# A change to a kernel

A Trainium2 kernel in Tile for eight cores. Each change is traced through the code before it is run; then its result is given, and at the end why.

## The inputs

From the reference program:

~~~python
D_MODEL = 1024
BATCH = 1
SEQ = 512
DEPTH = 1
D_RNN = D_MODEL
RNN_BLOCKS = 8
RNN_BLOCK_W = D_RNN // RNN_BLOCKS
CONV_RNN = 4
RG_LRU_C = 8.0
DIFF_HEADS = 4
DIFF_HEAD_DIM = 64
DIFF_QK = DIFF_HEADS * 2 * DIFF_HEAD_DIM
DIFF_WIDTH = DIFF_HEADS * 2 * DIFF_HEAD_DIM
FOX_HEADS = 8
FOX_HEAD_DIM = 64
FOX_WIDTH = FOX_HEADS * FOX_HEAD_DIM
N_BUCKETS = 32
MAX_EXACT = N_BUCKETS // 2
MAX_DISTANCE = 128
Q_BLOCK = 128
D_FF = ((8 * D_MODEL // 3 + 127) // 128) * 128
CONV_FFN = 3
N_BRANCH = 3
EPS = 1e-6
IN_WIDTHS = (D_RNN, D_RNN, DIFF_QK, DIFF_QK, DIFF_WIDTH, FOX_WIDTH, FOX_WIDTH, FOX_WIDTH, FOX_HEADS, N_BRANCH * D_MODEL)
N_IN = int(sum(IN_WIDTHS))
IN_SPLITS = tuple(int(v) for v in np.cumsum(IN_WIDTHS)[:-1])
kernel_name = "hybrid_rglru_diffattn_fox_gated_trunk"
~~~

The reference program's inputs, by name, type and shape, before any split over the cores:

~~~text
x: bfloat16 [1, 512, 1024]
norm1_g: bfloat16 [1, 1024]
w_in: bfloat16 [1, 1024, 8200]
rnn_conv_w: bfloat16 [1, 4, 1024]
rnn_conv_b: bfloat16 [1, 1024]
rg_w_r: bfloat16 [1, 8, 128, 128]
rg_b_r: bfloat16 [1, 1024]
rg_w_i: bfloat16 [1, 8, 128, 128]
rg_b_i: bfloat16 [1, 1024]
rg_a: bfloat16 [1, 1024]
diff_lq1: bfloat16 [1, 64]
diff_lk1: bfloat16 [1, 64]
diff_lq2: bfloat16 [1, 64]
diff_lk2: bfloat16 [1, 64]
diff_subln_g: bfloat16 [1, 128]
rel_bias: bfloat16 [32, 4]
fox_b_f: bfloat16 [1, 8]
gate_b: bfloat16 [1, 3, 1024]
w_br_rnn: bfloat16 [1, 1024, 1024]
w_br_diff: bfloat16 [1, 512, 1024]
w_br_fox: bfloat16 [1, 512, 1024]
w_out: bfloat16 [1, 1024, 1024]
norm2_g: bfloat16 [1, 1024]
ffn_up: bfloat16 [1, 1024, 5632]
ffn_conv_w: bfloat16 [1, 3, 5632]
ffn_conv_b: bfloat16 [1, 5632]
ffn_down: bfloat16 [1, 2816, 1024]
final_g: bfloat16 [1024]
~~~

## The kernel

This version passes the check below.

~~~python
import math
import numpy as np
import ml_dtypes
import concourse.bass as bass
import concourse.tile as tile
from concourse import mybir
BF = mybir.dt.bfloat16
F32 = mybir.dt.float32
HF = mybir.dt.float16
A = mybir.AluOpType
AF = mybir.ActivationFunctionType
AX = mybir.AxisListType
C8 = ("core_a", "core_b", "hbm")
NEG = -1.0e30
LNEXP = "natural_log_exp_and_others"
TANHEXP = "exp_and_others"
def input_shard_spec():
    return {
        "rnn_conv_w": (None, None, C8),
        "rnn_conv_b": (None, C8),
        "rg_w_r": (None, C8, None, None),
        "rg_b_r": (None, C8),
        "rg_w_i": (None, C8, None, None),
        "rg_b_i": (None, C8),
        "rg_a": (None, C8),
        "rel_bias": (None, ("core_a", "core_b")),
        "fox_b_f": (None, C8),
        "gate_b": (None, None, C8),
        "norm2_g": (None, C8),
        "final_g": (C8,),
        "w_br_rnn": (None, None, C8),
        "w_br_diff": (None, None, C8),
        "w_br_fox": (None, None, C8),
        "w_out": (None, None, C8),
        "ffn_down": (None, None, C8),
    }
def _bucket(n):
    if n < 16:
        return n
    v = 16 + int(np.float32(np.log(np.float32(n) / np.float32(16.0))) / np.float32(math.log(8.0)) * np.float32(16.0))
    return min(v, 31)
def _consts():
    i = np.arange(128)
    ident = (i[:, None] == i[None, :]).astype(np.float32)
    anti = (i[:, None] + i[None, :] == 127).astype(np.float32)
    mask = np.where(i[None, :] > i[:, None], NEG, 0.0).astype(np.float32)
    tri = (i[:, None] <= i[None, :]).astype(np.float32)
    pack = np.concatenate([ident, anti, mask, tri], axis=1).astype(ml_dtypes.bfloat16)
    oh = np.zeros((33, 768), np.float32)
    for y in range(767):
        d = 511 - y
        if d < 0:
            oh[32, y] = 1.0
        else:
            oh[_bucket(d), y] = 1.0
    return pack, oh.astype(ml_dtypes.bfloat16)
def kernel(tc, ins, outs):
    nc = tc.nc
    out = outs[0]
    ins = {k: v[tuple(slice(None) for _ in v.shape)] for k, v in ins.items()}
    pack, oh = _consts()
    pack_d = nc.inline_tensor(pack, name="cpack")
    oh_d = nc.inline_tensor(oh, name="coh")
    u_d = nc.dram_tensor("u_scratch", [1, 768], BF)
    NH = 2
    W = 512 // NH
    TH = 4 // NH
    LAM0 = 0.8 - 0.6 * math.exp(0.0)
    ROWS = [(0, 128), (128, 128), (256, 96)]
    with tc.sbuf_pool(name="const", bufs=1) as cp, tc.sbuf_pool(name="wts", bufs=1) as wp, \
            tc.sbuf_pool(name="act", bufs=1) as ap_, tc.sbuf_pool(name="recv", bufs=1) as rp, \
            tc.sbuf_pool(name="tmp", bufs=2) as tp, tc.psum_pool(name="ps", bufs=1) as pp, \
            tc.manual_schedule(engines={mybir.EngineType.PE, mybir.EngineType.Activation, mybir.EngineType.Pool, mybir.EngineType.DVE}):
        x_t = [ap_.tile([128, 1024], BF, name=f"x_t{t}", tag=f"row{t}") for t in range(4)]
        xs = ins["x"][0].rearrange("(t p) c -> p t c", p=128)
        cpk = cp.tile([128, 4, 128], BF, name="cpk")
        mhalf = cp.tile([128, 8], F32, name="mhalf")
        nc.vector.memset(mhalf[:], -0.5)
        for t in (0, 1, 3):
            nc.sync.dma_start(out=x_t[t][:], in_=xs[:, t, :])
        nc.scalar.dma_start(out=cpk[:], in_=pack_d[:, :].rearrange("p (a b) -> p a b", a=4))
        nc.scalar.dma_start(out=x_t[2][:], in_=xs[:, 2, :])
        nc.scalar.preload_act_table_set(LNEXP)
        relc = cp.tile([33, 1], BF, name="relc")
        nc.vector.memset(relc[32:33, :], NEG)
        nc.sync.dma_start(out=relc[0:32, :], in_=ins["rel_bias"])
        oh_sb = cp.tile([33, 768], BF, name="oh_sb")
        nc.sync.dma_start(out=oh_sb[:], in_=oh_d[:, :])
        NP = 12
        prow = cp.tile([NP, 128], BF, name="prow")
        g1row = cp.tile([8, 128], BF, name="g1row")
        nc.gpsimd.dma_start(out=g1row[:], in_=ins["norm1_g"][0].rearrange("(a b) -> a b", b=128))
        nc.gpsimd.dma_start(out=prow[0:1, :], in_=ins["rg_a"])
        nc.gpsimd.dma_start(out=prow[1:5, :], in_=ins["rnn_conv_w"][0])
        nc.gpsimd.dma_start(out=prow[5:6, :], in_=ins["rnn_conv_b"])
        nc.gpsimd.dma_start(out=prow[6:7, :], in_=ins["rg_b_r"])
        nc.gpsimd.dma_start(out=prow[7:8, :], in_=ins["rg_b_i"])
        nc.gpsimd.dma_start(out=prow[8:11, :], in_=ins["gate_b"][0])
        nc.gpsimd.dma_start(out=prow[11:12, :], in_=ins["diff_subln_g"])
        pid = nc.partition_id()
        BUFS = {"mm": 2, "s": 2, "t": 2, "o": 2}
        def psum(tag, shape=(128, 512), dt=F32):
            return pp.tile(list(shape), dt, name=tag, tag=tag, bufs=BUFS[tag])
        def mm_ps(shape=(128, 512)):
            return psum("mm", shape)
        yr_all = [rp.tile([128, 8, 256], HF, name=f"yr_all{c}") for c in range(2)]
        yd_all = [rp.tile([128, 8, 128], HF, name=f"yd_all{c}") for c in range(2)]
        yf_all = [rp.tile([64, 8, 256], HF, name=f"yf_all{c}") for c in range(2)]
        m_all = [rp.tile([128, 8, W], BF, name=f"m_all{c}") for c in range(NH)]
        x1_all = [rp.tile([128, 8, W], BF, name=f"x1_all{c}") for c in range(NH)]
        ss_all = [rp.tile([128, 8, TH], F32, name=f"ss_all{c}") for c in range(NH)]
        h_all = [[rp.tile([ROWS[j][1], 8, W], BF, name=f"h_all{c}_{j}") for j in range(3)] for c in range(NH)]
        x2_all = [rp.tile([128, 8, 128], BF, name=f"x2_all{t}") for t in range(4)]
        ss3_all = [rp.tile([128, 8, 1], F32, name=f"ss3_all{t}") for t in range(4)]
        shared = [*yr_all, *yd_all, *yf_all, *m_all, *x1_all, *ss_all, *[t for l in h_all for t in l], *x2_all, *ss3_all]
        with tc.collective(replica_groups=[list(range(8))], shared_outs=[t[:] for t in shared], sems=NH * 9 + 8) as cc:
            sem_i = [0]
            def ag(dst, src, pat="R p f -> S p R f"):
                k = sem_i[0]
                sem_i[0] += 1
                inc = cc.remote_dma_broadcast_einops(dst, src, remote_sem=cc.sems[k], repeat=pat)
                cc.wait_inc(cc.sems[k], inc, acquire=[dst])
            ident, anti, maskn, tri = (cpk[:, i, :] for i in range(4))
            w_in = ins["w_in"][0]
            def wslice(dst, src, off, n):
                nc.sync.dma_start(out=dst, in_=src[:, bass.ds(off, n)].rearrange("(k p) c -> p k c", p=128))
            def wtile(name, n=128, tag=None):
                return wp.tile([128, 8, n], BF, name=name, tag=tag or name)
            ident16 = cp.tile([128, 128], HF, name="ident16")
            onesb = cp.tile([128, 128], BF, name="onesb")
            nc.vector.memset(onesb[:], 1.0)
            wz = ap_.tile([128, 512], BF, name="wz", tag="kT")
            nc.vector.memset(wz[:], 0.0)
            onesf = cp.tile([128, 128], F32, name="onesf")
            nc.vector.memset(onesf[:], 1.0)
            ccol = ap_.tile([128, 4, 128], HF, name="ccol")
            nc.vector.memset(ccol[:], 0.0)
            qz = [ap_.tile([128, 256], HF, name=f"qz{c}") for c in range(2)]
            for c in range(2):
                nc.vector.memset(qz[c][:], 0.0)
            xp = ap_.tile([128, 515], HF, name="xp")
            nc.vector.memset(xp[:, 0:3], 0.0)
            qaug = ap_.tile([128, 512], HF, name="qaug")
            kaug = ap_.tile([128, 512], HF, name="kaug")
            nc.vector.memset(qaug[:], 0.0)
            for i in range(3):
                wps = psum("o", (128, 512))
                nc.tensor.matmul(wps[:], lhsT=onesb[:], rhs=wz[:], start=True, stop=True)
            ss = ap_.tile([128, 4], F32, name="ss")
            rstd = ap_.tile([128, 4], F32, name="rstd")
            diag = ap_.tile([128, 4, 128], HF, name="diag")
            hT = [ap_.tile([128, 2, 512], HF, name=f"hT{i}") for i in range(4)]
            rb = ap_.tile([128, 512], HF, name="rb")
            ssb = ap_.tile([128, 4], F32, name="ssb")
            junk = [ap_.tile([128, 1024], BF, name="junk", tag=f"a{k}") for k in ("v", "2")]
            def stat(t):
                nc.scalar.activation(junk[0][:, 0:512], x_t[t][:, 0:512], AF.Square, scale=1.0 / 32, accum_out=ss[:, t:t + 1])
                nc.vector.scalar_tensor_tensor(junk[1][:, 0:512], x_t[t][:, 512:1024], 1.0 / 1024, x_t[t][:, 512:1024], A.mult, A.mult, accum_out=ssb[:, t:t + 1])
            def rstd1(h):
                h2 = slice(2 * h, 2 * h + 2)
                nc.vector.scalar_tensor_tensor(ss[:, h2], ss[:, h2], 1e-6, ssb[:, h2], A.add, A.add)
                nc.gpsimd.tensor_tensor(rstd[:, h2], ss[:, h2], mhalf[:, 0:2], A.pow)
            def mkdiag(t):
                nc.vector.tensor_scalar(diag[:, t, :], ident, rstd[:, t:t + 1], None, A.mult)
            def raw_t(t, pss):
                for kp in range(4):
                    for k2 in range(2):
                        kd = kp * 2 + k2
                        nc.tensor.transpose(pss[kp][:, k2, (t % 2) * 128:(t % 2 + 1) * 128], x_t[t][:, kd * 128:(kd + 1) * 128], ident)
            def raw_evac(hh_, pss, kps):
                for kp in kps:
                    dst = hT[kp][:, :, hh_ * 256:(hh_ + 1) * 256]
                    if kp % 2 == 0:
                        nc.vector.tensor_tensor(dst, pss[kp][:], g1[:, 2 * kp:2 * kp + 2].unsqueeze(2).to_broadcast([128, 2, 256]), A.mult)
                    else:
                        for k2 in range(2):
                            kd = 2 * kp + k2
                            nc.scalar.activation(dst[:, k2, :], pss[kp][:, k2, :], AF.Copy, scale=g1[:, kd:kd + 1])
            g1 = cp.tile([128, 8], F32, name="g1")
            stat(0)
            stat(1)
            rstd1(0)
            h0 = [psum(tag, (128, 2, 256), BF) for tag in ("mm", "s", "mm", "s")]
            raw_t(0, h0)
            gps = psum("t", (128, 8), BF)
            nc.tensor.transpose(gps[:], g1row[:], ident[0:8, 0:8])
            nc.vector.tensor_copy(g1[:], gps[:])
            raw_t(1, h0)
            raw_evac(0, h0, range(4))
            h1 = [psum(tag, (128, 2, 256), BF) for tag in ("t", "t", "o", "o")]
            raw_t(2, h1)
            raw_t(3, h1)
            stat(2)
            raw_evac(1, h1, range(4))
            stat(3)
            u_sb = cp.tile([1, 768], BF, name="u_sb")
            for lo, n in ((0, 512), (512, 256)):
                ups_ = psum("s", (1, n))
                nc.tensor.matmul(ups_[:], lhsT=relc[:], rhs=oh_sb[:, lo:lo + n], start=True, stop=True)
                nc.scalar.activation(u_sb[:, lo:lo + n], ups_[:], AF.Copy)
            def ls_a(e, zz):
                nc.vector.scalar_tensor_tensor(e, zz, -1.0, zz, A.mult, A.min)
                nc.scalar.activation(e, e, AF.Exp)
            def ls_b(e):
                nc.scalar.activation(e, e, AF.Ln, bias=1.0)
            def ls_c(dst, e, zz):
                nc.vector.scalar_tensor_tensor(dst, zz, 0.0, e, A.min, A.subtract)
            pps = psum("t", (128, NP), BF)
            nc.tensor.transpose(pps[:], prow[:], ident[0:NP, 0:NP])
            pc = cp.tile([128, NP], F32, name="pc")
            nc.vector.tensor_copy(pc[:], pps[:])
            cw, cb = pc[:, 1:5], pc[:, 5:6]
            nc.vector.tensor_copy(ident16[:], ident)
            ident16 = ident16[:]
            mkdiag(0)
            mkdiag(1)
            rstd1(1)
            lnh = cp.tile([128, 1], F32, name="lnh")
            nc.gpsimd.memset(lnh[:], math.log(0.5))
            cdiag = cp.tile([128, 4, 128], HF, name="cdiag")
            for j in range(4):
                nc.vector.tensor_scalar(cdiag[:, j, :], ident, cw[:, j:j + 1], None, A.mult)
            z = ap_.tile([128, 4], F32, name="z")
            lsa = cp.tile([128, 1], F32, name="lsa")
            lse1 = cp.tile([128, 1], F32, name="lse1")
            ls_a(lse1[:], pc[:, 0:1])
            ls_b(lse1[:])
            mkdiag(2)
            mkdiag(3)
            pch = cp.tile([128, 5], F32, name="pch")
            nc.vector.tensor_scalar(pch[:], pc[:, 6:11], 0.5, None, A.mult)
            sgl = cp.tile([128, 1], F32, name="sgl")
            nc.vector.tensor_scalar(sgl[:], pc[:, 11:12], 1.0 - LAM0, None, A.mult)
            ls_c(lsa[:], lse1[:], pc[:, 0:1])
            sp4 = cp.tile([128, 2], F32, name="sp4")
            nc.vector.tensor_scalar(sp4[:, 0:1], lsa[:], 4.0, None, A.mult)
            nc.vector.tensor_scalar(sp4[:, 1:2], lsa[:], 8.0, None, A.mult)
            w_xr, w_v, w_dk, w_dq, w_fqk, w_gr = wtile("w_xr"), wtile("w_v", 193), wtile("w_dk"), wtile("w_dq"), wtile("w_fqk"), wtile("w_gr")
            w_g = wp.tile([128, 8, 3, 128], BF, name="w_g")
            wslice(w_xr[:], w_in, pid * 128, 128)
            wslice(w_v[:, :, 192:193], w_in, pid + 5120, 1)
            wslice(w_v[:, :, 0:128], w_in, (pid // 2) * 128 + 3072, 128)
            wslice(w_v[:, :, 128:192], w_in, pid * 64 + 4608, 64)
            bf_c = cp.tile([128, 1], BF, name="bf_c")
            nc.sync.dma_start(out=bf_c[:], in_=ins["fox_b_f"].to_broadcast([128, 1]))
            wslice(w_dk[:], w_in, (pid // 2) * 128 + 2560, 128)
            wr = wp.tile([128, 2, 128], BF, name="wr")
            nc.sync.dma_start(out=wr[:, 0, :], in_=ins["rg_w_r"][0, 0])
            nc.sync.dma_start(out=wr[:, 1, :], in_=ins["rg_w_i"][0, 0])
            wslice(w_dq[:], w_in, (pid // 2) * 128 + 2048, 128)
            nc.sync.dma_start(out=u_d[:, :], in_=u_sb[:])
            fprow = cp.tile([4, 2, 352], BF, name="fprow")
            nc.sync.dma_start(out=fprow[0:3], in_=ins["ffn_conv_w"][0].rearrange("j (g c) -> j g c", g=2)[:, :, bass.ds(pid * 352, 352)])
            nc.sync.dma_start(out=fprow[3:4], in_=ins["ffn_conv_b"].rearrange("j (g c) -> j g c", g=2)[:, :, bass.ds(pid * 352, 352)])
            prow2 = cp.tile([2, 128], BF, name="prow2")
            nc.sync.dma_start(out=prow2[0:1, :], in_=ins["norm2_g"])
            nc.sync.dma_start(out=prow2[1:2, :], in_=ins["final_g"].unsqueeze(0))
            wslice(w_fqk[:, :, 0:64], w_in, pid * 64 + 3584, 64)
            wslice(w_fqk[:, :, 64:128], w_in, pid * 64 + 4096, 64)
            hank = cp.tile([128, 512], BF, name="hank")
            hsrc = u_d[0, bass.ds(128 - (pid % 2) * 128, 640)]
            nc.sync.dma_start(out=hank[:], in_=bass.AP(hsrc.tensor, hsrc.offset, [[1, 128], [1, 512]]))
            wslice(w_gr[:], w_in, pid * 128 + 1024, 128)
            for b in range(3):
                wslice(w_g[:, :, b, :], w_in, pid * 128 + (5128 + 1024 * b), 128)
            lqk = cp.tile([128, 4, 64], BF, name="lqk")
            for i, n in enumerate(("diff_lq1", "diff_lk1", "diff_lq2", "diff_lk2")):
                nc.gpsimd.dma_start(out=lqk[:, i, :], in_=ins[n].to_broadcast([128, 64]))
            nc.gpsimd.memset(qaug[64:65, :], -1.0)
            nc.gpsimd.memset(qaug[96:97, :], -1.0)
            trif = cp.tile([128, 128], F32, name="trif")
            nc.gpsimd.tensor_copy(trif[:], tri)
            ups = [ap_.tile([128, 2, 514], HF, name=f"up{j}") for j in range(3)]
            for u in ups:
                nc.gpsimd.memset(u[:, :, 0:2], 0.0)
            def proj(w, ps, ks=range(8), rhs=None):
                for kd in ks:
                    nc.tensor.matmul(ps, lhsT=w[:, kd, :], rhs=(hn(kd) if rhs is None else rhs(kd)), start=(kd == 0), stop=(kd == 7))
            hN = [ap_.tile([128, 2, 512], HF, name=f"hN{i}", tag=f"row{i}") for i in range(4)]
            def norm_h(i):
                nc.vector.tensor_tensor(hN[i][:], hT[i][:], rb[:].unsqueeze(1).to_broadcast([128, 2, 512]), A.mult)
            def hn(kd, sl=slice(None)):
                return hN[kd // 2][:, kd % 2, sl]
            vv = ap_.tile([128, 4, 192], HF, name="vv")
            def vproj(t, tag):
                ps = psum(tag, (128, 193))
                for kd in range(8):
                    nc.tensor.matmul(ps[:], lhsT=hT[kd // 2][:, kd % 2, t * 128:(t + 1) * 128], rhs=w_v[:, kd, :], start=(kd == 0), stop=(kd == 7))
                return ps
            def v_evac(t, ps):
                nc.scalar.activation(vv[:, t, :], ps[:, 0:192], AF.Copy, scale=rstd[:, t:t + 1])
            def z_evac(t, ps):
                nc.vector.scalar_tensor_tensor(z[:, t:t + 1], ps[:, 192:193], rstd[:, t:t + 1], bf_c[:, 0:1], A.mult, A.add)
            fpc = cp.tile([128, 6, 4], F32, name="fpc")
            fdiag = ap_.tile([128, 3, 3, 128], HF, name="fdiag")
            pc2 = cp.tile([128, 2], F32, name="pc2")
            g2c, fgc = pc2[:, 0:1], pc2[:, 1:2]
            gd = cp.tile([128, 128], BF, name="gd")
            def prep_ffn():
                p2s = psum("s", (128, 2), BF)
                nc.tensor.transpose(p2s[:], prow2[:], ident[0:2, 0:2])
                nc.vector.tensor_copy(pc2[:], p2s[:])
                fps = psum("s", (128, 6, 4), BF)
                for g in range(2):
                    for j, (o_, n) in enumerate(ROWS):
                        nc.tensor.transpose(fps[0:n, g * 3 + j, :], fprow[:, g, o_:o_ + n], ident[0:4, 0:4])
                nc.gpsimd.memset(fpc[:], 0.0)
                for g in range(2):
                    nc.vector.tensor_copy(fpc[:, 3 * g:3 * g + 2, :], fps[:, 3 * g:3 * g + 2, :])
                    nc.vector.tensor_copy(fpc[0:96, 3 * g + 2, :], fps[0:96, 3 * g + 2, :])
                for j in range(3):
                    for i in range(3):
                        nc.gpsimd.tensor_scalar(fdiag[:, j, i, :], ident, fpc[:, j, i:i + 1], None, A.mult)
            def prep_fg():
                nc.gpsimd.tensor_scalar(gd[:], ident, fgc, None, A.mult)
            xr_ps = mm_ps()
            proj(w_xr, xr_ps[:], rhs=lambda kd: hT[kd // 2][:, kd % 2, :])
            v0 = vproj(0, "s")
            v_evac(0, v0)
            rps_ = psum("o")
            for t in range(4):
                nc.tensor.matmul(rps_[:, t * 128:(t + 1) * 128], lhsT=onesb[:], rhs=diag[:, t, :], start=True, stop=True)
            nc.vector.tensor_copy(rb[:], rps_[:])
            nc.vector.tensor_tensor(xp[:, 3:515], xr_ps[:], rb[:], A.mult)
            z_evac(0, v0)
            v1 = vproj(1, "t")
            v_evac(1, v1)
            z_evac(1, v1)
            nc.scalar.preload_act_table_set(TANHEXP)
            norm_h(0)
            v2 = vproj(2, "s")
            v_evac(2, v2)
            z_evac(2, v2)
            ps = mm_ps()
            for j in range(4):
                nc.tensor.matmul(ps[:], lhsT=cdiag[:, j, :], rhs=xp[:, j:j + 512], start=(j == 0), stop=(j == 3))
            xcb = ap_.tile([128, 512], HF, name="xcb")
            nc.scalar.activation(xcb[:], ps[:], AF.Identity, bias=cb)
            norm_h(1)
            v3 = vproj(3, "t")
            z_evac(3, v3)
            lsg = ap_.tile([128, 4], F32, name="lsg")
            lse4 = ap_.tile([128, 4], F32, name="lse4")
            nc.vector.scalar_tensor_tensor(lse4[:], z[:], -1.0, z[:], A.mult, A.min)
            norm_h(2)
            tri_t = []
            for i in range(2):
                ps = psum("o")
                nc.tensor.matmul(ps[:], lhsT=wr[:, i, :], rhs=xcb[:], start=True, stop=True)
                tt = ap_.tile([128, 512], F32, name=f"tgate{i}", tag=f"tgate{i}")
                nc.scalar.activation(tt[:], ps[:], AF.Tanh, scale=0.5, bias=pch[:, i:i + 1])
                tri_t.append(tt)
            tr, ti = tri_t
            v_evac(3, v3)
            nc.scalar.preload_act_table_set(LNEXP)
            av = ap_.tile([128, 512], F32, name="av", tag="av")
            a2 = ap_.tile([128, 512], F32, name="a2", tag="a2")
            nc.scalar.activation(lse4[:], lse4[:], AF.Exp)
            nc.scalar.activation(lse4[:], lse4[:], AF.Ln, bias=1.0)
            nc.scalar.activation(a2[:], tr[:], AF.Exp, scale=sp4[:, 1:2], bias=sp4[:, 1:2])
            norm_h(3)
            kT = ap_.tile([128, 512], HF, name="kT", tag="kT")
            ps = mm_ps()
            proj(w_dk, ps[:], rhs=lambda kd: hT[kd // 2][:, kd % 2, :])
            nc.vector.tensor_tensor(kT[:], ps[:], rb[:], A.mult)
            ls_c(lsg[:], lse4[:], z[:])
            nc.vector.tensor_scalar(a2[:], a2[:], 1.0 - 2.0 ** -24, None, A.min)
            ps = mm_ps((128, 256))
            half_pe = pid % 2
            proj(w_dq, ps[:], rhs=lambda kd: hn(kd).rearrange("p (a b i) -> p a b i", a=2, b=2)[:, :, bass.ds(half_pe, 1), :].rearrange("p a b i -> p a (b i)"))
            nc.vector.tensor_scalar(qz[0][0:64, :], ps[0:64, :], 0.125, None, A.mult)
            nc.scalar.activation(qz[1][64:128, :], ps[64:128, :], AF.Copy, scale=0.125)
            cps = psum("t", (128, 4))
            nc.tensor.matmul(cps[:], lhsT=trif[:], rhs=lsg[:], start=True, stop=False)
            for t in range(3):
                nc.tensor.matmul(cps[:, t + 1:4], lhsT=onesf[:], rhs=lsg[:, t:t + 1].to_broadcast([128, 3 - t]), start=False, stop=(t == 2))
            nc.vector.tensor_copy(ccol[:, :, 64:65], cps[:].unsqueeze(2))
            nc.vector.tensor_tensor(ccol[:, :, 96:97], cps[:].unsqueeze(2), ccol[:, :, 64:65], A.subtract)
            def unit_s(L, score):
                s = psum("s", (128, L))
                score(s)
                nm = tp.tile([128, 1], F32, name="nm", bufs=4)
                nc.vector.tensor_reduce(nm[:], s[:], AX.X, A.max, negate=True)
                p = tp.tile([128, 512], HF, name="p", bufs=4)
                l = tp.tile([128, 1], F32, name="l", bufs=4)
                nc.scalar.activation(p[:, 0:L], s[:], AF.Exp, bias=nm[:], accum_out=l[:])
                return p, l
            def unit_r(u):
                rl = tp.tile([128, 1], F32, name="rl", bufs=4)
                nc.vector.reciprocal(rl[:], u[1][:])
                return u[0], rl
            def unit_t(L, p, rhs, dt, act):
                pt_ps = psum("t", (128, L), dt)
                for b in range(L // 128):
                    if dt == HF:
                        nc.tensor.transpose(pt_ps[:, b * 128:(b + 1) * 128], p[:, b * 128:(b + 1) * 128], rhs)
                    else:
                        nc.tensor.matmul(pt_ps[:, b * 128:(b + 1) * 128], lhsT=p[:, b * 128:(b + 1) * 128], rhs=rhs, start=True, stop=True)
                pt = tp.tile([128, 512], HF, name="pt", bufs=3)
                if act:
                    nc.scalar.activation(pt[:, 0:L], pt_ps[:], AF.Copy)
                else:
                    nc.vector.tensor_copy(pt[:, 0:L], pt_ps[:])
                return pt
            def d_s(a, c):
                L = 256 if a == 0 else 512
                off = 256 if a == 0 else 0
                def score(s):
                    nc.tensor.matmul(s[:], lhsT=qz[c][:, a * 128:(a + 1) * 128], rhs=kT[:, 0:L], start=True, stop=False)
                    nc.tensor.matmul(s[:], lhsT=anti, rhs=hank[:, off:off + L], start=False, stop=True)
                return unit_s(L, score)
            def d_t(a, u):
                return unit_t(256 if a == 0 else 512, u[0], ident16, HF, False)
            def pv(o, pt, vcols, nb, swap=False):
                for b in range(nb):
                    x_, y_ = pt[:, b * 128:(b + 1) * 128], vv[:, b, vcols]
                    nc.tensor.matmul(o, lhsT=y_ if swap else x_, rhs=x_ if swap else y_, start=(b == 0), stop=(b == nb - 1))
            yd = [ap_.tile([128, 128], HF, name=f"yd{c}") for c in range(2)]
            def d_pv1(a, u, pt):
                o = psum("o", (128, 128))
                pv(o[:], pt, slice(0, 128), 2 + 2 * a)
                rc = tp.tile([128, 1], F32, name="rc")
                nc.vector.tensor_tensor(rc[:], u[1][:], lam[:], A.mult)
                o1 = tp.tile([128, 128], F32, name="o1")
                nc.vector.tensor_scalar(o1[:], o[:], rc[:], None, A.mult)
                return o1
            def d_pv0(a, u, pt, o1):
                o = psum("o", (128, 128))
                pv(o[:], pt, slice(0, 128), 2 + 2 * a)
                od = tp.tile([128, 128], F32, name="od")
                nc.vector.scalar_tensor_tensor(od[:], o[:], u[1][:], o1[:], A.mult, A.subtract)
                return od
            def d_sq(od):
                sso = tp.tile([128, 1], F32, name="sso")
                oj = tp.tile([128, 128], F32, name="oj")
                nc.scalar.activation(oj[:], od[:], AF.Square, scale=1.0 / math.sqrt(128.0), accum_out=sso[:])
                return sso
            def d_rs(sso):
                nc.vector.tensor_scalar(sso[:], sso[:], 1e-6, None, A.add)
                rso = tp.tile([128, 1], F32, name="rso")
                nc.gpsimd.tensor_tensor(rso[:], sso[:], mhalf[:, 0:1], A.pow)
                return rso
            def d_on(od, rso):
                on = tp.tile([128, 128], HF, name="on")
                nc.vector.tensor_scalar(on[:], od[:], rso[:], None, A.mult)
                return on
            def d_out(a, on):
                tps = psum("t", (128, 128), HF)
                nc.tensor.transpose(tps[:], on[:], ident16)
                nc.vector.tensor_scalar(yd[a][:], tps[:], sgl[:], None, A.mult)
                ag(yd_all[a][:], yd[a][:])
            yf = [ap_.tile([64, 256], HF, name=f"yf{c}") for c in range(2)]
            def f_s(i):
                L = 128 * (i + 1)
                def score(s):
                    nc.tensor.matmul(s[:], lhsT=qaug[:, i * 128:(i + 1) * 128], rhs=kaug[:, 0:L], start=True, stop=False)
                    nc.tensor.matmul(s[:, L - 128:L], lhsT=ident, rhs=maskn, start=False, stop=True)
                return unit_s(L, score)
            def f_r(u):
                p, rl = unit_r(u)
                dg = tp.tile([128, 128], HF, name="dgf", bufs=2)
                nc.vector.tensor_scalar(dg[:], ident, rl[:], None, A.mult)
                return p, dg
            def f_t(i, u):
                return unit_t(128 * (i + 1), u[0], u[1][:], F32, True)
            def f_pv(i, pt):
                o = psum("o", (64, 128))
                pv(o[:], pt, slice(128, 192), i + 1, swap=True)
                nc.vector.tensor_copy(yf[i // 2][:, (i % 2) * 128:(i % 2 + 1) * 128], o[:])
                if i % 2 == 1:
                    ag(yf_all[i // 2][:], yf[i // 2][:])
            tg = [ap_.tile([128, 512], HF, name=f"tg{b}") for b in range(3)]
            def gate(b, c):
                cs = slice(c * W, (c + 1) * W)
                ps = mm_ps((128, W))
                proj(w_g[:, :, b, :], ps[:], rhs=lambda kd: hn(kd, cs))
                nc.scalar.activation(tg[b][:, cs], ps[:], AF.Tanh, scale=0.5, bias=pch[:, 2 + b:3 + b])
            hr = ap_.tile([128, 512], F32, name="hr")
            gx = ap_.tile([128, 512], F32, name="gx", tag="tgate0")
            gs = ap_.tile([128, 512], F32, name="gs", tag="tgate1")
            def rnn_proj(c):
                cs = slice(c * W, (c + 1) * W)
                ps = mm_ps((128, W))
                proj(w_gr, ps[:], rhs=lambda kd: hn(kd, cs))
                nc.scalar.activation(gx[:, cs], ps[:], AF.Copy)
                nc.scalar.activation(gs[:, cs], gx[:, cs], AF.Square, scale=math.sqrt(0.044715))
            def rnn_g1(c):
                cs = slice(c * W, (c + 1) * W)
                nc.vector.scalar_tensor_tensor(gs[:, cs], gs[:, cs], 1.0, gx[:, cs], A.add, A.mult)
            def rnn_tanh(c):
                cs = slice(c * W, (c + 1) * W)
                nc.scalar.activation(gs[:, cs], gs[:, cs], AF.Tanh, scale=math.sqrt(2.0 / math.pi))
                nc.gpsimd.tensor_scalar(gs[:, cs], gs[:, cs], 1.0, None, A.add)
                nc.gpsimd.tensor_tensor(gs[:, cs], gs[:, cs], gx[:, cs], A.mult)
            def rnn_scan(c):
                cs = slice(c * W, (c + 1) * W)
                nc.vector.tensor_tensor_scan(hr[:, cs], av[:, cs], ix[:, cs], 0.0 if c == 0 else hr[:, c * W - 1:c * W], A.mult, A.add)
            def rnn_out(c):
                cs = slice(c * W, (c + 1) * W)
                yr = ap_.tile([128, W], HF, name=f"yr{c}")
                nc.vector.scalar_tensor_tensor(yr[:], gs[:, cs], 0.5, hr[:, cs], A.mult, A.mult)
                ag(yr_all[c][:], yr[:])
            w_brd = wp.tile([128, 4, 128], BF, name="w_brd")
            nc.sync.dma_start(out=w_brd[:], in_=ins["w_br_diff"][0].rearrange("(k p) c -> p k c", p=128))
            w_brr = wtile("w_brr", tag="w_xr")
            nc.sync.dma_start(out=w_brr[:], in_=ins["w_br_rnn"][0].rearrange("(k p) c -> p k c", p=128))
            w_brf = wp.tile([64, 8, 128], BF, name="w_brf")
            nc.sync.dma_start(out=w_brf[:], in_=ins["w_br_fox"][0].rearrange("(k p) c -> p k c", p=64))
            w_o = wtile("w_o", tag="w_dk")
            nc.sync.dma_start(out=w_o[:], in_=ins["w_out"][0].rearrange("(k p) c -> p k c", p=128))
            xo_sb = ap_.tile([128, 4, 128], BF, name="xo_sb")
            nc.sync.dma_start(out=xo_sb[:], in_=ins["x"][0][:, bass.ds(pid * 128, 128)].rearrange("(t p) c -> p t c", p=128))
            w_up = wp.tile([128, 8, 2, 352], BF, name="w_up")
            for g in range(2):
                wslice(w_up[:, :, g, :], ins["ffn_up"][0], pid * 352 + 2816 * g, 352)
            w_dn = wp.tile([128, 8, 3, 128], BF, name="w_dn")
            dn = ins["ffn_down"][0].rearrange("(r q) c -> q r c", q=352)
            for j, (o_, n) in enumerate(ROWS):
                nc.sync.dma_start(out=w_dn[0:n, :, j, :], in_=dn[o_:o_ + n])
            xoT = ap_.tile([128, 512], BF, name="xoT")
            fgb = cp.tile([128, 128], F32, name="fgb")
            def prep_xo():
                tps = psum("t", (128, 512), BF)
                for t in range(4):
                    nc.tensor.transpose(tps[:, t * 128:(t + 1) * 128], xo_sb[:, t, :], ident)
                nc.vector.tensor_copy(xoT[:], tps[:])
            def prep_fgb():
                gps = psum("s", (128, 128))
                nc.tensor.matmul(gps[:], lhsT=onesb[:], rhs=gd[:], start=True, stop=True)
                nc.vector.tensor_copy(fgb[:], gps[:])
            ydv = [y[:].rearrange("p (h b) i -> p h b i", b=2) for y in yd_all]
            bm = {}
            def branches_a(c):
                cs = slice(c * W, (c + 1) * W)
                ps0 = mm_ps((128, W))
                for h in range(4):
                    nc.tensor.matmul(ps0[:], lhsT=w_brd[:, h, :], rhs=ydv[c][:, h], start=(h == 0), stop=(h == 3))
                m0 = ap_.tile([128, W], HF, name=f"m0_{c}")
                nc.vector.scalar_tensor_tensor(m0[:], tg[1][:, cs], 1.0, ps0[:], A.add, A.mult)
                ps1 = mm_ps((128, W))
                for r in range(8):
                    nc.tensor.matmul(ps1[:], lhsT=w_brr[:, r, :], rhs=yr_all[c][:, r, :], start=(r == 0), stop=(r == 7))
                m1 = ap_.tile([128, W], HF, name=f"m1_{c}")
                nc.vector.scalar_tensor_tensor(m1[:], tg[0][:, cs], 1.0, ps1[:], A.add, A.mult)
                nc.vector.tensor_tensor(m0[:], m0[:], m1[:], A.add)
                bm[c] = (m0, m1)
            def branches_b(c):
                cs = slice(c * W, (c + 1) * W)
                m0, m1 = bm[c]
                ps2 = mm_ps((128, W))
                for r in range(8):
                    nc.tensor.matmul(ps2[:], lhsT=w_brf[:, r, :], rhs=yf_all[c][:, r, :], start=(r == 0), stop=(r == 7))
                nc.vector.scalar_tensor_tensor(m1[:], tg[2][:, cs], 1.0, ps2[:], A.add, A.mult)
                mb = ap_.tile([128, W], BF, name=f"mb{c}")
                nc.vector.tensor_tensor(mb[:], m0[:], m1[:], A.add)
                ag(m_all[c][:], mb[:])
            x1n = ap_.tile([128, 4, 128], F32, name="x1n", tag="tgate0")
            x1_ = [None] * NH
            def x1_send(c):
                cs = slice(c * W, (c + 1) * W)
                ps = psum("o", (128, W))
                for r in range(8):
                    nc.tensor.matmul(ps[:], lhsT=w_o[:, r, :], rhs=m_all[c][:, r, :], start=(r == 0), stop=(r == 7))
                x1 = ap_.tile([128, W], F32, name=f"x1_{c}", tag=f"mw0_{c}")
                nc.vector.scalar_tensor_tensor(x1[:], ps[:], 0.5, xoT[:, cs], A.mult, A.add)
                x1b = ap_.tile([128, W], BF, name=f"x1b{c}")
                nc.vector.tensor_scalar(x1b[:], x1[:], g2c, None, A.mult)
                ag(x1_all[c][:], x1b[:])
                x1s = ap_.tile([128, W], HF, name=f"x1s{c}")
                nc.scalar.activation(x1s[:], x1[:], AF.Square)
                x1_[c] = x1
                return x1s
            def ss_send(c, x1s):
                sps = psum("o", (128, TH))
                for t in range(TH):
                    nc.tensor.matmul(sps[:, t:t + 1], lhsT=x1s[:, t * 128:(t + 1) * 128], rhs=onesb[:, 0:1], start=True, stop=True)
                ssp = ap_.tile([128, TH], F32, name=f"ssp{c}")
                nc.vector.tensor_copy(ssp[:], sps[:])
                ag(ss_all[c][:], ssp[:])
            x1h_ = [None] * NH
            def x1_half(c):
                x1h_[c] = ap_.tile([128, W], HF, name=f"x1h{c}")
                nc.gpsimd.tensor_copy(x1h_[c][:], x1_[c][:])
            def x1_nat(c):
                x1h = x1h_[c]
                tps = psum("t", (128, W), HF)
                for t in range(TH):
                    nc.tensor.transpose(tps[:, t * 128:(t + 1) * 128], x1h[:, t * 128:(t + 1) * 128], ident16)
                nc.scalar.activation(x1n[:, c * TH:(c + 1) * TH, :].rearrange("p t c -> p (t c)"), tps[:], AF.Copy)
            rsb = [None] * NH
            dgs = [None] * NH
            def rstd2_a(c):
                ss2 = ap_.tile([128, TH], F32, name=f"ss2_{c}")
                nc.vector.tensor_reduce(ss2[:], ss_all[c][:].rearrange("p r t -> p t r"), AX.X, A.add)
                nc.vector.tensor_scalar(ss2[:], ss2[:], 1.0 / 1024, 1e-6, A.mult, A.add)
                rs2 = ap_.tile([128, TH], F32, name=f"rs2_{c}")
                nc.gpsimd.tensor_tensor(rs2[:], ss2[:], mhalf[:, 0:TH], A.pow)
                dgs[c] = []
                for t in range(TH):
                    dg = tp.tile([128, 128], HF, name="dg", bufs=4)
                    nc.vector.tensor_scalar(dg[:], ident, rs2[:, t:t + 1], None, A.mult)
                    dgs[c].append(dg)
            def rstd2_b(c):
                rps = psum("o", (128, W))
                for t in range(TH):
                    nc.tensor.matmul(rps[:, t * 128:(t + 1) * 128], lhsT=onesb[:], rhs=dgs[c][t][:], start=True, stop=True)
                r_ = ap_.tile([128, W], F32, name=f"rsb{c}", tag=f"mw1_{c}")
                nc.scalar.activation(r_[:], rps[:], AF.Copy)
                rsb[c] = r_
            def up_mm(c, j, gs_=(0, 1), ps=None):
                o_, n = ROWS[j]
                ps = ps if ps is not None else mm_ps((128, 2, W))
                for g in gs_:
                    for kd in range(8):
                        nc.tensor.matmul(ps[0:n, g, :], lhsT=w_up[:, kd, g, o_:o_ + n], rhs=x1_all[c][:, kd, :], start=(kd == 0), stop=(kd == 7))
                return ps
            def up_evac(c, j, ps):
                n, b = ROWS[j][1], c * W
                nc.vector.tensor_tensor(ups[j][0:n, :, 2 + b:2 + b + W], ps[0:n], rsb[c][0:n, :].unsqueeze(1).to_broadcast([n, 2, W]), A.mult)
            def taps(c, j):
                n, b = ROWS[j][1], c * W
                u, k = ups[j], 3 + j
                uv = tp.tile([128, W], HF, name="uv", bufs=3)
                nc.scalar.activation(uv[0:n, :], u[0:n, 1, 2 + b:2 + b + W], AF.Identity, scale=fpc[0:n, k, 2:3], bias=fpc[0:n, k, 3:4])
                nc.vector.scalar_tensor_tensor(uv[0:n, :], u[0:n, 1, 1 + b:1 + b + W], fpc[0:n, k, 1:2], uv[0:n, :], A.mult, A.add)
                nc.vector.scalar_tensor_tensor(uv[0:n, :], u[0:n, 1, b:b + W], fpc[0:n, k, 0:1], uv[0:n, :], A.mult, A.add)
                return uv
            def conv(c, j):
                n, b = ROWS[j][1], c * W
                u = ups[j]
                cps_ = psum("s", (128, W))
                for i in range(3):
                    nc.tensor.matmul(cps_[0:n, :], lhsT=fdiag[0:n, j, i, 0:n], rhs=u[0:n, 0, b + i:b + i + W], start=(i == 0), stop=(i == 2))
                ug = tp.tile([128, W], HF, name="ug", bufs=3)
                nc.scalar.activation(ug[0:n, :], cps_[0:n, :], AF.Gelu_apprx_tanh, bias=fpc[0:n, j, 3:4])
                return ug
            def hsend(c, j, ug, uv):
                n = ROWS[j][1]
                hh = ap_.tile([n, W], BF, name=f"hh{c}{j}")
                nc.vector.tensor_tensor(hh[:], ug[0:n, :], uv[0:n, :], A.mult)
                ag(h_all[c][j][:], hh[:])
            dps = [[None] * TH for _ in range(NH)]
            def down(c, j, ts=None):
                for t in (range(TH) if ts is None else ts):
                    if j == 0:
                        dps[c][t] = psum("to"[c], (128, 128))
                    for r in range(8):
                        nc.tensor.matmul(dps[c][t][:], lhsT=h_all[c][j][:, r, t * 128:(t + 1) * 128], rhs=w_dn[0:ROWS[j][1], r, j, :],
                                         start=(j == 0 and r == 0), stop=(j == 2 and r == 7))
            def x2_send(c, t):
                g = c * TH + t
                x2 = ap_.tile([128, 128], F32, name=f"x2_{g}", tag=f"x2_{g}")
                nc.vector.tensor_tensor(x2[:], dps[c][t][:], x1n[:, g, :], A.add)
                x2b = ap_.tile([128, 128], BF, name=f"x2b{g}")
                ss3 = ap_.tile([128, 1], F32, name=f"ss3_{g}")
                j2 = tp.tile([128, 128], F32, name="j2", tag="oj")
                nc.vector.tensor_tensor(x2b[:], x2[:], fgb[:], A.mult)
                nc.scalar.activation(j2[:], x2[:], AF.Square, scale=1.0 / 32, accum_out=ss3[:])
                ag(x2_all[g][:], x2b[:])
                ag(ss3_all[g][:], ss3[:])
            def final(g):
                ss4 = ap_.tile([128, 1], F32, name=f"ss4_{g}")
                nc.vector.tensor_reduce(ss4[:], ss3_all[g][:], AX.XY, A.add)
                nc.vector.tensor_scalar(ss4[:], ss4[:], 1e-6, None, A.add)
                rs4 = ap_.tile([128, 1], F32, name=f"rs4_{g}")
                nc.gpsimd.tensor_tensor(rs4[:], ss4[:], mhalf[:, 0:1], A.pow)
                of_ = ap_.tile([128, 8, 128], BF, name=f"of{g}", tag=f"row{g}")
                nc.vector.tensor_scalar(of_[:], x2_all[g][:, :, 0:128], rs4[:], None, A.mult)
                nc.sync.dma_start(out=out[0, g * 128:(g + 1) * 128, :], in_=of_[:].rearrange("p r c -> p (r c)"))
            lprod = cp.tile([128, 2, 64], F32, name="lprod")
            nc.vector.tensor_tensor(lprod[:], lqk[:, 0:4:2, :], lqk[:, 1:4:2, :], A.mult)
            lsum = cp.tile([128, 2], F32, name="lsum")
            nc.vector.tensor_reduce(lsum[:], lprod[:], AX.X, A.add)
            uA1 = d_s(0, 1)
            uA0 = d_s(0, 0)
            nc.scalar.activation(a2[:], a2[:], AF.Ln, scale=-1.0, bias=1.0)
            nc.scalar.activation(a2[:], a2[:], AF.Exp, scale=0.5, bias=lnh[:])
            nc.scalar.activation(av[:], tr[:], AF.Exp, scale=sp4[:, 0:1], bias=sp4[:, 0:1])
            lexp = cp.tile([128, 2], F32, name="lexp")
            nc.scalar.activation(lexp[:], lsum[:], AF.Exp)
            fq_ps = mm_ps()
            proj(w_fqk, fq_ps[:])
            ix = ap_.tile([128, 512], F32, name="ix")
            nc.vector.scalar_tensor_tensor(ix[:], ti[:], 1.0, xcb[:], A.add, A.mult)
            uA1 = unit_r(uA1)
            uA0 = unit_r(uA0)
            cck = psum("o")
            for t in range(4):
                nc.tensor.matmul(cck[:, t * 128:(t + 1) * 128], lhsT=ccol[:, t, :], rhs=ident16, start=True, stop=True)
            nc.scalar.preload_act_table_set(TANHEXP)
            nc.scalar.activation(kaug[64:128, :], cck[64:128, :], AF.Copy)
            ptA1 = d_t(0, uA1)
            ptA0 = d_t(0, uA0)
            rnn_proj(0)
            nc.vector.tensor_scalar(qaug[0:64, :], fq_ps[0:64, :], 0.125, None, A.mult)
            nc.vector.tensor_copy(kaug[0:64, :], fq_ps[64:128, :])
            prep_ffn()
            prep_fg()
            lam = cp.tile([128, 1], F32, name="lam")
            nc.vector.tensor_tensor(lam[:], lexp[:, 0:1], lexp[:, 1:2], A.subtract)
            nc.vector.tensor_scalar(lam[:], lam[:], LAM0, None, A.add)
            o1A = d_pv1(0, uA1, ptA1)
            odA = d_pv0(0, uA0, ptA0, o1A)
            ssA = d_sq(odA)
            nc.vector.tensor_tensor(ix[:], a2[:], ix[:], A.mult)
            rsA = d_rs(ssA)
            rnn_g1(0)
            rnn_tanh(0)
            gate(1, 0)
            uF0 = f_s(0)
            uF1 = f_s(1)
            onA = d_on(odA, rsA)
            rnn_scan(0)
            gate(0, 0)
            d_out(0, onA)
            rnn_out(0)
            uF0 = f_r(uF0)
            uF1 = f_r(uF1)
            gate(2, 0)
            rnn_proj(1)
            ptF0 = f_t(0, uF0)
            ptF1 = f_t(1, uF1)
            uB1 = d_s(1, 1)
            uB0 = d_s(1, 0)
            f_pv(0, ptF0)
            f_pv(1, ptF1)
            rnn_g1(1)
            rnn_scan(1)
            rnn_tanh(1)
            uB1 = unit_r(uB1)
            uB0 = unit_r(uB0)
            gate(0, 1)
            ptB1 = d_t(1, uB1)
            ptB0 = d_t(1, uB0)
            uF2 = f_s(2)
            uF3 = f_s(3)
            o1B = d_pv1(1, uB1, ptB1)
            odB = d_pv0(1, uB0, ptB0, o1B)
            ssB = d_sq(odB)
            rsB = d_rs(ssB)
            rnn_out(1)
            branches_a(0)
            uF2 = f_r(uF2)
            uF3 = f_r(uF3)
            onB = d_on(odB, rsB)
            branches_b(0)
            d_out(1, onB)
            ptF2 = f_t(2, uF2)
            ptF3 = f_t(3, uF3)
            gate(1, 1)
            f_pv(2, ptF2)
            f_pv(3, ptF3)
            prep_xo()
            gate(2, 1)
            prep_fgb()
            gdum = cp.tile([128, 1], F32, name="gdum")
            nc.scalar.activation(gdum[:], mhalf[:, 0:1], AF.Gelu_apprx_tanh)
            s0 = x1_send(0)
            x1_half(0)
            branches_a(1)
            ss_send(0, s0)
            branches_b(1)
            rstd2_a(0)
            x1_nat(0)
            u00 = up_mm(0, 0)
            rstd2_b(0)
            up_evac(0, 0, u00)
            v00 = taps(0, 0)
            u01 = up_mm(0, 1, (0,))
            s1 = x1_send(1)
            up_mm(0, 1, (1,), u01)
            x1_half(1)
            up_evac(0, 1, u01)
            g00 = conv(0, 0)
            ss_send(1, s1)
            hsend(0, 0, g00, v00)
            v01 = taps(0, 1)
            u02 = up_mm(0, 2)
            up_evac(0, 2, u02)
            x1_nat(1)
            g01 = conv(0, 1)
            hsend(0, 1, g01, v01)
            rstd2_a(1)
            v02 = taps(0, 2)
            u10 = up_mm(1, 0)
            g02 = conv(0, 2)
            rstd2_b(1)
            up_evac(1, 0, u10)
            hsend(0, 2, g02, v02)
            v10 = taps(1, 0)
            u11 = up_mm(1, 1)
            up_evac(1, 1, u11)
            g10 = conv(1, 0)
            hsend(1, 0, g10, v10)
            v11 = taps(1, 1)
            u12 = up_mm(1, 2)
            up_evac(1, 2, u12)
            g11 = conv(1, 1)
            hsend(1, 1, g11, v11)
            v12 = taps(1, 2)
            down(0, 0)
            g12 = conv(1, 2)
            hsend(1, 2, g12, v12)
            down(0, 1)
            down(0, 2)
            x2_send(0, 0)
            x2_send(0, 1)
            down(1, 0)
            down(1, 1)
            final(0)
            down(1, 2, (0,))
            x2_send(1, 0)
            down(1, 2, (1,))
            x2_send(1, 1)
            final(1)
            final(2)
            final(3)
~~~

## The check

Each version is built for the chip and then run in the instruction-level simulator with its race detector on. The run must end, and the outputs must be finite and agree with the reference within bounds. A version can fail by a data race, a semaphore race, a deadlock, NaN or inf, wrong values, a read of memory that it has not written, or a refusal by the build. The simulator fills memory that was never written with NaN and refuses most reads of bytes that still belong to an earlier tile. Tile gives a tile its slot at its first write; tiles of one tag take their slots in the order in which the code first writes them, while other ready work may be reordered; a deadlock over slots is found when the kernel is built. The race detector takes semaphore waits and drains, with what follows from them, as order. Queue order serves between TensorE's matmuls and transposes, except in the row-tile case below; on another engine it does not order a compute instruction's write after an earlier compute instruction's read, whatever the distance. It also counts as data races, when nothing orders them, two engines on one PSUM bank and 32-partition quadrant, reads included; two matmuls from different row tiles of one tiling mode into one bank and quadrant; and two Pool instructions in which different Q7 cores both read or both write the same 16 partitions, the cores being counted from each operand's start partition. A wait on an engine's compute instruction covers its earlier compute instructions. Most reads of SBUF or PSUM bytes last written under another tensor's name are refused, padding included.

## Change 1, to the kernel above

~~~diff
--- before.py
+++ after.py
@@ -149,7 +149,7 @@
             ss = ap_.tile([128, 4], F32, name="ss")
             rstd = ap_.tile([128, 4], F32, name="rstd")
             diag = ap_.tile([128, 4, 128], HF, name="diag")
-            hT = [ap_.tile([128, 2, 512], HF, name=f"hT{i}") for i in range(4)]
+            hT = [ap_.tile([128, 2, 512], HF, name=f"hT{i}", tag=f"hT{i}") for i in range(4)]
             rb = ap_.tile([128, 512], HF, name="rb")
             ssb = ap_.tile([128, 4], F32, name="ssb")
             junk = [ap_.tile([128, 1024], BF, name="junk", tag=f"a{k}") for k in ("v", "2")]
@@ -353,6 +353,8 @@
             tr, ti = tri_t
             v_evac(3, v3)
             nc.scalar.preload_act_table_set(LNEXP)
+            prep_ffn()
+            prep_fg()
             av = ap_.tile([128, 512], F32, name="av", tag="av")
             a2 = ap_.tile([128, 512], F32, name="a2", tag="a2")
             nc.scalar.activation(lse4[:], lse4[:], AF.Exp)
@@ -364,16 +366,16 @@
             proj(w_dk, ps[:], rhs=lambda kd: hT[kd // 2][:, kd % 2, :])
             nc.vector.tensor_tensor(kT[:], ps[:], rb[:], A.mult)
             ls_c(lsg[:], lse4[:], z[:])
-            nc.vector.tensor_scalar(a2[:], a2[:], 1.0 - 2.0 ** -24, None, A.min)
             ps = mm_ps((128, 256))
             half_pe = pid % 2
             proj(w_dq, ps[:], rhs=lambda kd: hn(kd).rearrange("p (a b i) -> p a b i", a=2, b=2)[:, :, bass.ds(half_pe, 1), :].rearrange("p a b i -> p a (b i)"))
+            nc.vector.tensor_scalar(qz[1][64:128, :], ps[64:128, :], 0.125, None, A.mult)
             nc.vector.tensor_scalar(qz[0][0:64, :], ps[0:64, :], 0.125, None, A.mult)
-            nc.scalar.activation(qz[1][64:128, :], ps[64:128, :], AF.Copy, scale=0.125)
             cps = psum("t", (128, 4))
             nc.tensor.matmul(cps[:], lhsT=trif[:], rhs=lsg[:], start=True, stop=False)
             for t in range(3):
                 nc.tensor.matmul(cps[:, t + 1:4], lhsT=onesf[:], rhs=lsg[:, t:t + 1].to_broadcast([128, 3 - t]), start=False, stop=(t == 2))
+            nc.vector.tensor_scalar(a2[:], a2[:], 1.0 - 2.0 ** -24, None, A.min)
             nc.vector.tensor_copy(ccol[:, :, 64:65], cps[:].unsqueeze(2))
             nc.vector.tensor_tensor(ccol[:, :, 96:97], cps[:].unsqueeze(2), ccol[:, :, 64:65], A.subtract)
             def unit_s(L, score):
@@ -476,13 +478,15 @@
                 proj(w_g[:, :, b, :], ps[:], rhs=lambda kd: hn(kd, cs))
                 nc.scalar.activation(tg[b][:, cs], ps[:], AF.Tanh, scale=0.5, bias=pch[:, 2 + b:3 + b])
             hr = ap_.tile([128, 512], F32, name="hr")
-            gx = ap_.tile([128, 512], F32, name="gx", tag="tgate0")
-            gs = ap_.tile([128, 512], F32, name="gs", tag="tgate1")
+            gx = ap_.tile([128, 512], F32, name="gx", tag="hT0")
+            gs = ap_.tile([128, 512], F32, name="gs", tag="hT1")
             def rnn_proj(c):
                 cs = slice(c * W, (c + 1) * W)
                 ps = mm_ps((128, W))
                 proj(w_gr, ps[:], rhs=lambda kd: hn(kd, cs))
                 nc.scalar.activation(gx[:, cs], ps[:], AF.Copy)
+            def rnn_sq(c):
+                cs = slice(c * W, (c + 1) * W)
                 nc.scalar.activation(gs[:, cs], gx[:, cs], AF.Square, scale=math.sqrt(0.044715))
             def rnn_g1(c):
                 cs = slice(c * W, (c + 1) * W)
@@ -671,53 +675,53 @@
             nc.vector.tensor_tensor(lprod[:], lqk[:, 0:4:2, :], lqk[:, 1:4:2, :], A.mult)
             lsum = cp.tile([128, 2], F32, name="lsum")
             nc.vector.tensor_reduce(lsum[:], lprod[:], AX.X, A.add)
+            rnn_proj(0)
+            nc.scalar.activation(a2[:], a2[:], AF.Ln, scale=-1.0, bias=1.0)
             uA1 = d_s(0, 1)
+            nc.scalar.activation(a2[:], a2[:], AF.Exp, scale=0.5, bias=lnh[:])
             uA0 = d_s(0, 0)
-            nc.scalar.activation(a2[:], a2[:], AF.Ln, scale=-1.0, bias=1.0)
-            nc.scalar.activation(a2[:], a2[:], AF.Exp, scale=0.5, bias=lnh[:])
+            cck = psum("o")
+            for t in range(4):
+                nc.tensor.matmul(cck[:, t * 128:(t + 1) * 128], lhsT=ccol[:, t, :], rhs=ident16, start=True, stop=True)
             nc.scalar.activation(av[:], tr[:], AF.Exp, scale=sp4[:, 0:1], bias=sp4[:, 0:1])
             lexp = cp.tile([128, 2], F32, name="lexp")
             nc.scalar.activation(lexp[:], lsum[:], AF.Exp)
+            nc.scalar.preload_act_table_set(TANHEXP)
+            nc.scalar.activation(kaug[64:128, :], cck[64:128, :], AF.Copy)
+            rnn_sq(0)
             fq_ps = mm_ps()
             proj(w_fqk, fq_ps[:])
             ix = ap_.tile([128, 512], F32, name="ix")
             nc.vector.scalar_tensor_tensor(ix[:], ti[:], 1.0, xcb[:], A.add, A.mult)
             uA1 = unit_r(uA1)
             uA0 = unit_r(uA0)
-            cck = psum("o")
-            for t in range(4):
-                nc.tensor.matmul(cck[:, t * 128:(t + 1) * 128], lhsT=ccol[:, t, :], rhs=ident16, start=True, stop=True)
-            nc.scalar.preload_act_table_set(TANHEXP)
-            nc.scalar.activation(kaug[64:128, :], cck[64:128, :], AF.Copy)
+            nc.vector.tensor_tensor(ix[:], a2[:], ix[:], A.mult)
             ptA1 = d_t(0, uA1)
             ptA0 = d_t(0, uA0)
-            rnn_proj(0)
+            gate(1, 0)
             nc.vector.tensor_scalar(qaug[0:64, :], fq_ps[0:64, :], 0.125, None, A.mult)
             nc.vector.tensor_copy(kaug[0:64, :], fq_ps[64:128, :])
-            prep_ffn()
-            prep_fg()
             lam = cp.tile([128, 1], F32, name="lam")
             nc.vector.tensor_tensor(lam[:], lexp[:, 0:1], lexp[:, 1:2], A.subtract)
             nc.vector.tensor_scalar(lam[:], lam[:], LAM0, None, A.add)
             o1A = d_pv1(0, uA1, ptA1)
             odA = d_pv0(0, uA0, ptA0, o1A)
             ssA = d_sq(odA)
-            nc.vector.tensor_tensor(ix[:], a2[:], ix[:], A.mult)
-            rsA = d_rs(ssA)
             rnn_g1(0)
             rnn_tanh(0)
-            gate(1, 0)
+            rsA = d_rs(ssA)
+            gate(0, 0)
             uF0 = f_s(0)
             uF1 = f_s(1)
+            rnn_scan(0)
             onA = d_on(odA, rsA)
-            rnn_scan(0)
-            gate(0, 0)
+            gate(2, 0)
             d_out(0, onA)
             rnn_out(0)
             uF0 = f_r(uF0)
             uF1 = f_r(uF1)
-            gate(2, 0)
             rnn_proj(1)
+            rnn_sq(1)
             ptF0 = f_t(0, uF0)
             ptF1 = f_t(1, uF1)
             uB1 = d_s(1, 1)
~~~

### Trace

1. Hunks in order:
 - `hT` gets explicit tags `hT0`..`hT3`.
 - `prep_ffn()` and `prep_fg()` move up, before `av`/`a2`: PSUM tag "s", `pc2`, `fpc`, `fdiag`, `gd`.
 - The `qz[1]` evacuation moves from ACT to DVE, and the `a2` clamp moves behind the `cps` matmuls.
 - `gx`, `gs` move from tags `tgate0/1` to `hT0/1`, and `rnn_sq` is split out of `rnn_proj`.
 - The main sequence is reordered: `rnn_proj(0)`, `cck`, the a2 chain, `ix`, gates, scan and `rsA`.

2. Slot sizes. `hT{i}` is 2×512 fp16 = 2048 bytes per partition; `gx` and `gs` are 512 fp32 = 2048 bytes. Neither tag grows. `tgate0` still holds `tr` and later `x1n` (4×128 fp32 = 2048). SBUF use does not rise.

3. Does `gx` overwrite a live `hT0`? Readers of `hT0` are the `w_xr` proj, `vproj(0..3)`, `norm_h(0)` and `proj(w_dk, ... hT[kd // 2])`. All are written before `rnn_proj(0)`, whose `nc.scalar.activation(gx[:, cs], ...)` is the first write of the new tile. After `norm_h`, `hn` reads `hN`, not `hT`. The release waits for PE and DVE work that does not depend on `gx`. `hT1`/`gs` follows the same list with `norm_h(1)`; closed.

4. Are bytes of `gx`/`gs` read before being written under those names? Trip c=0: `gx` columns 0:256 by ACT Copy, `rnn_sq(0)` writes `gs` 0:256, `rnn_g1(0)` reads both, then `rnn_tanh(0)`. Trip c=1: `rnn_proj(1)`, `rnn_sq(1)` fill 256:512 before `rnn_g1(1)`. Every read is covered.

5. `x1n` now follows `tr` directly in `tgate0`. The last read of `tr` is the ACT `av` Exp, and `x1n` is also written by ACT, so queue order would not suffice. `rnn_scan(0)` on DVE consumes `av`, hence waits on that Exp; its result leads through `yr`, the gathers, `x1`, `x1h` and the PE transposes that `x1_nat`'s ACT copy waits for. A wait chain exists.

6. Early `prep_ffn`: are its inputs there? `prow2` and `fprow` are loaded on sync earlier; `ident` and `fpc`'s own memset are in place. Tag "s" allocations run v0, v2, `p2s`, `fps`, uA1, uA0. `p2s` needs `v_evac(0)`/`z_evac(0)`; `fps` needs those of t=2; uA1 needs the `pc2` copy. Each precedes it on its engine. DVE waits on the Pool `fpc` memset, which sits behind only startup Pool work, so no cycle. The 96-row case reads `fps[0:96]`, exactly what was written. The Pool operands of `prep_ffn` and `prep_fg` all start at partition 0, so core ranges agree among them.

7. `qz[1]` on DVE: PSUM rows 64:128 to SBUF rows 64:128, fp16 out, one PSUM input; the Trainium skill's PSUM page allows a VectorE PSUM read of any dtype. Its value is the same ×0.125. The zero rows 0:64 come from the memset.

8. `a2` chain: ACT Exp, DVE min, ACT Ln, ACT Exp, then DVE `ix = a2*ix`. The clamp still precedes Ln in program order, and `ix` is formed from `ti`, `xcb` before the product. `1 - a2` stays positive; no NaN arises.

9. Tag "mm": w_dk, w_dq, rnn(0), fq, gate(1,0), gate(0,0), gate(2,0), rnn(1). gate(1,0) needs `gx`'s copy; gate(0,0) needs fq's two DVE reads, which precede its emission and need nothing from it. Tag "o": the tanh tiles, `cck`, o1A, odA; `cck` is read by the `kaug` copy. Tag "t" keeps its order.

10. Could fixed queues cycle? ACT: gx, Ln, uA1 Exp, Exp, uA0 Exp, av, lexp, kaug, Square. PE: rnn(0), uA1, uA0, `cck`, fq, transposes, gate. DVE: `ccol`, maxima, `ix`, reciprocals, pt copies. `cck` needs `ccol`, done before the maxima. Later DVE `rnn_g1(0)` precedes `d_rs`; Pool's two `gs` operations precede the pow, and `onA` waits after the scan. No backward edge.

11. Tables: Copy under LNEXP is harmless, since the skill's ScalarE page puts copy in every set; Square still follows the TANHEXP preload. Gather order, and so semaphore numbering, is unchanged.

12. Nothing found fails. The riskiest access is ACT's `gx` write into `hT0`, closed by the `w_dk` projection and `norm_h(0)` preceding it and being covered by the release. The forecast is a pass.

Verdict before the run: it passes the check (chance of passing: 90 in 100).

### Result

The version passed the check.

## Why change 1 passed

A near version deadlocked:

~~~text
concourse.bass_interp.DeadlockException: Deadlock detected!
Tile gx_528 (needed by I-563, InstActivation from kernel.py::487) is waiting for a slot of tag 'tgate0' of pool 'act' (bufs=1); all of that tag's slots are held by tgate0_450.
If the tiles on a line above must be live at the same time, raise bufs= for their tag or give some of them another tag.
Core 0, ins I-564, InstActivation from kernel.py::679 deadlocked waiting for instruction I-563, InstActivation from kernel.py::487 to start in instruction I-564
Core 0, ins I-572, InstActivation from kernel.py::388 deadlocked waiting for instruction I-564, InstActivation from kernel.py::679 to start in instruction I-572
[cut]
~~~

From that version to this one:

~~~diff
--- before.py
+++ after.py
@@ -150,5 +150,5 @@
             rstd = ap_.tile([128, 4], F32, name="rstd")
             diag = ap_.tile([128, 4, 128], HF, name="diag")
-            hT = [ap_.tile([128, 2, 512], HF, name=f"hT{i}") for i in range(4)]
+            hT = [ap_.tile([128, 2, 512], HF, name=f"hT{i}", tag=f"hT{i}") for i in range(4)]
             rb = ap_.tile([128, 512], HF, name="rb")
             ssb = ap_.tile([128, 4], F32, name="ssb")
@@ -479,6 +479,6 @@
                 nc.scalar.activation(tg[b][:, cs], ps[:], AF.Tanh, scale=0.5, bias=pch[:, 2 + b:3 + b])
             hr = ap_.tile([128, 512], F32, name="hr")
-            gx = ap_.tile([128, 512], F32, name="gx", tag="tgate0")
-            gs = ap_.tile([128, 512], F32, name="gs", tag="tgate1")
+            gx = ap_.tile([128, 512], F32, name="gx", tag="hT0")
+            gs = ap_.tile([128, 512], F32, name="gs", tag="hT1")
             def rnn_proj(c):
                 cs = slice(c * W, (c + 1) * W)
~~~

`rnn_proj(0)` now stands ahead of the last read of `tr`. Its `nc.scalar.activation(gx[:, cs], ps[:], AF.Copy)` is the first write of `gx`, and in the ACT order it precedes `nc.scalar.activation(av[:], tr[:], AF.Exp, ...)`. `tr` lives in tag `tgate0`.

The near version kept `gx` in `tgate0`. Its message says that gx_528, needed by I-563, waits for a slot of `tgate0` with bufs=1, held by tgate0_450, which is `tr`, the tile that the code names with `name=f"tgate{i}"` for i = 0. I-564 waits for I-563; its line, kernel.py::679, is the Ln on `a2`, the next ACT instruction after the `gx` copy. The `av` Exp that would end `tr` stands behind both on the same manually scheduled ACT queue. The slot can therefore never be freed. The rule comes from the message and the stated slot behaviour: a tile takes its slot at its first write, after the earlier tile's accessors.

The line that prevents this is `gx = ap_.tile([128, 512], F32, name="gx", tag="hT0")`. Every reader of `hT[0]` (the `w_xr` projection, `vproj`, `norm_h(0)`, the `w_dk` projection) is written before `rnn_proj(0)` and needs nothing from `gx`. `gs` in `hT1` likewise follows finished readers. Both tags hold 2048 bytes per partition, so no space is added.

On a chip. No chip run of this version is shown, and a pass in the simulator leaves that open.

The trace in hindsight. The forecast was right. Step 3 decided it: it listed the readers of `hT0` and found each ahead of the first write of `gx` and independent of it. Step 10 listed the ACT order, in which the `gx` copy precedes `av`, and found no cycle. Step 5 noted that the last read of `tr` is the `av` Exp, but it did not connect this with the reason `gx` had to leave `tgate0`.

The result settles the doubts about slot cycles for tags "s", "mm" and "o" and about reuse of `hT0` and `hT1`, as far as the simulator goes. No step rested on left-out lines.

To carry over. When a first write of a tile in a bufs=1 tag is moved earlier on a fixed engine queue, check that every access of the tag's previous tile stands before that write or can finish without it; a reader left later on the same queue deadlocks.
